# A change to a kernel

A Trainium2 kernel in raw Bass. Each change is traced through the code before it is run; then its result is given, and at the end why.

## The inputs

From the reference program:

~~~python
D_MODEL = 1024
BATCH = 1
SEQ = 2048
DEPTH = 1
CHUNK = 64
N_MIXERS = 2
N_POOL_LAYERS = (DEPTH + N_MIXERS - 1) // N_MIXERS
N_GLA_LAYERS = DEPTH // N_MIXERS
POOL_WIDTH = D_MODEL
POOL_WINDOWS = (2, 4, 8, 16)
POOL_GROUPS = len(POOL_WINDOWS)
POOL_GROUP_DIM = POOL_WIDTH // POOL_GROUPS
GLA_HEADS = 4
GLA_KEY_WIDTH = D_MODEL // 2
GLA_VALUE_WIDTH = D_MODEL
GLA_HEAD_K = GLA_KEY_WIDTH // GLA_HEADS
GLA_HEAD_V = GLA_VALUE_WIDTH // GLA_HEADS
GLA_GATE_RANK = 16
GLA_GATE_NORMALIZER = 16.0
GLA_IN_WIDTH = 2 * GLA_KEY_WIDTH + 2 * GLA_VALUE_WIDTH + GLA_GATE_RANK
RMS_EPS = 1e-6
GRID_W = 64
NA_W = D_MODEL // 2
NA_HEAD_DIM = 64
NA_HEADS = NA_W // NA_HEAD_DIM
NA_KH = 8
NA_KW = 16
ML_W = D_MODEL // 2
ML_HEADS = 4
ML_HEAD_DIM = ML_W // ML_HEADS
MIX_W = NA_W + ML_W
ML_CHUNK = 64
CONV_W = 5
EPS = 1e-6
IN_SPLITS = (NA_W,) * 4 + (ML_W,) * 5 + (ML_HEADS,) * 4
IN_W = 4 * NA_W + 5 * ML_W + 4 * ML_HEADS
_drawn_inputs = setup_inputs
def setup_inputs(seed=0):
    out = dict(first_inputs(seed))
    for name, value in second_inputs(seed + 1).items():
        if name != "x":
            out[name + "_2"] = value
    return out
def setup_inputs(seed=0):
    import zlib
    import numpy as np
    out = dict(_drawn_inputs(seed))
    spreads = {}
    factors = {'norm_w': 3.917,
     'pool_group_b': 5.295,
     'final_norm_w': 2.858,
     'b_ada_2': 4.042,
     'norm_w_2': 2.854,
     'conv_b_2': 64.0,
     'rpb_2': 8.0,
     'ml_norm_w_2': 3.64}
    for name, (base, spread) in spreads.items():
        noise = np.random.default_rng([zlib.crc32(name.encode()), seed]).standard_normal(out[name].shape)
        drawn = base * np.exp(spread * noise) if base else spread * noise
        out[name] = __import__('jax').numpy.asarray(drawn.astype(out[name].dtype))
    for name, factor in factors.items():
        out[name] = (out[name] * factor).astype(out[name].dtype)
    return out
~~~

## The kernel

This version passes the check below. Parts that the changes do not touch are left out, as marked.

~~~python
from contextlib import ExitStack
import concourse.bass as bass
from concourse import mybir
F32 = mybir.dt.float32
F32R = mybir.dt.float32r
ALU = mybir.AluOpType
ACT = mybir.ActivationFunctionType
P = 128
S = 2048
D = 1024
KT = D // P
NT = S // P
TB = 4
# ... lines 14 to 45 left out
    def sem(self, name, step=1, kind="engine"):
# ... lines 47 to 56 left out
    def dsem(self, name, kind="queue"):
        return self.sem(name, 16, kind)
    def dsems(self, name, n, kind="queue"):
# ... lines 60 to 70 left out
    def at(self, name, kb, shape, dt=F32):
        self.uid += 1
        return self.nc.alloc_sbuf_tensor_at(f"{name}_{self.uid}", list(shape), dt, offset=BASE + int(kb * 1024))
# ... lines 74 to 109 left out
class Norm:
    def __init__(self, k, hT, ident, mhalf, pairs):
        self.k, self.hT, self.ident, self.mhalf = k, hT, ident, mhalf
        self.tp = [pairs[m % 2 if m < 4 else 0] for m in range(NT)]
        early = [k.at(f"xe{i}", 96 + 4 * i, [P, D]) for i in range(4)]
        late = [k.at(f"xl{i}", (198, 202, 168)[i], [P, D]) for i in range(3)]
        self.x = [early[m % 4] if m < 12 else late[m % 3] for m in range(NT)]
        self.junk = [k.at("je", 112, [P, D]), k.at("jl", 172, [P, D])]
        self.st = k.at("nst", 206.78125, [P, NT, 3])
# ... lines 119 to 122 left out
    def load(self, e, w, m, place_read=None):
        if 4 <= m < 12:
            w.wait_ge(*self.turned.ge(2 * (m - 4) + 2))
        if m == 14:
            w.wait_ge(*place_read)
        if m == 15:
            w.wait_ge(*self.turned.ge(2 * 12 + 2))
        s, _ = self.x_in[m]
        e.dma_start(self.x[m][:], self.k.io["x"][0][m * P:(m + 1) * P, :]).then_inc(*s.inc())
    def square(self, e, w, m, place_read):
# ... lines 133 to 137 left out
        e.activation(self.junk[m >= 12][:], self.x[m][:], ACT.Square, accum_out=self.st[:, m, 0:1]).then_inc(*self.ssq.inc())
# ... lines 139 to 147 left out
    def stat(self, e, w, m):
        w.wait_ge(*self.ssq.ge(m + 1))
        e.tensor_scalar(self.st[:, m, 1:2], self.st[:, m, 0:1], 1.0 / D, EPS, ALU.mult, ALU.add).then_inc(*self.mean.inc())
# ... lines 151 to 160 left out
    def power(self, e, w, m):
        w.wait_ge(*self.mean.ge(m + 1))
        e.tensor_tensor(self.st[:, m, 2:3], self.st[:, m, 1:2], self.mhalf[:], ALU.pow).then_inc(*self.rstd.inc())
# ... lines 164 to 171 left out
class Mixer:
    def __init__(self, k, hT, banks, norm):
# ... lines 174 to 204 left out
        self.cols = [x for g in range(4) for x in (g * 256, g * 256 + P, D + g * 256, D + g * 256 + P)]
        self.order = [(4 * g + a, tb) for g in range(4) for tb in range(TB) for a in ((0, 1, 2, 3) if g else (2, 3, 0, 1))]
        self.rank = {u: u + 2 * KT if u < 2 else u + 2 * KT - 2 for u in range(16)}
        self.at = {x: n for n, x in enumerate(self.order)}
        self.bank = [n % 4 if n < 16 else (n - 16) % 5 for n in range(64)]
        self.pg = [banks[b] for b in self.bank]
        self.before = [max((p for p in range(n) if self.bank[p] == self.bank[n]), default=None) for n in range(64)]
# ... lines 212 to 231 left out
    def sp(self, e, out):
# ... lines 233 to 238 left out
        def gate_weights(g):
            w.wait_ge(*self.wp_full.ge(4 * g + 4))
            e.dma_start(self.rawg[:], self.win[:, :, D + g * 256:D + g * 256 + 256]).then_inc(*self.rawg_in.inc())
# ... lines 242 to 267 left out
        norm.load(e, w, 0)
        norm.load(e, w, 1)
        e.dma_start(self.nw[:], io["norm_w"][0].rearrange("(j p) -> p j", p=P), allow_slow_non_contiguous=True).then_inc(*self.nw_in.inc())
        e.dma_start(self.rawg[:, :, 0:P], self.win[:, :, D:D + P]).then_inc(*self.rawg_in.inc())
        e.dma_start(self.rawg[:, :, P:2 * P], self.win[:, :, D + P:D + 2 * P]).then_inc(*self.rawg2_in.inc())
        norm.load(e, w, 2)
        norm.load(e, w, 3)
        u_weights(0)
        group_w(0)
        for m in range(4, 8):
            norm.load(e, w, m)
# ... lines 279 to 281 left out
        for n, (u, tb) in enumerate(self.order):
            g, a = u // 4, u % 4
            if n < 8:
                norm.load(e, w, 8 + n, self.wp_full.ge(4))
# ... lines 286 to 300 left out
    def act(self, e, out):
# ... lines 302 to 314 left out
        def first_unit(a):
            w.wait_ge(*(self.rawg_in, self.rawg2_in)[a].ge(1))
            w.wait_ge(*self.nw_in.ge(1))
            for x in range(KT):
                e.activation(self.wu[2 + a][:, 0, x], self.rawg[:, x, a * P:(a + 1) * P], ACT.Copy,
                             scale=self.nw[:, x:x + 1]).then_inc(*self.w_hi.inc())
# ... lines 321 to 680 left out
class FirstOut:
    BANKS = (3, 4, 0, 1, 2, 5)
    def __init__(self, k, banks, mixer, ident, mhalf):
        self.k, self.mixer, self.ident, self.mhalf = k, mixer, ident, mhalf
        self.wv = k.io["pool_out_w"][0].rearrange("(k p) n -> p k n", p=P)
        self.pg, self.tp = [banks[i] for i in self.BANKS], banks[6:8]
        self.ws = [k.at(f"ws{i}", 32 * i, [P, 2, 4, D], F32R) for i in range(2)]
        self.ys = [k.at(f"ys{i}", 64 + 32 * i, [P, 2, KT, W], F32R) for i in range(2)]
        self.hr, self.xr = [k.at(f"hr{i}", 128 + 4 * i, [P, D]) for i in range(4)], k.at("xr", 144, [P, D])
        self.h1r = [k.at(f"h1{i}", 148 + 4 * i, [P, D]) for i in range(2)]
        self.A, self.B, self.fw, self.nw = k.at("A", 156, [P, D]), k.at("B", 168, [P, D]), k.at("fw", 172, [P, D]), k.at("onw", 184.25, [P, D])
        self.raw = [k.at(f"oraw{i}", 160 + 2 * i, [P, W]) for i in range(4)]
        self.tr = [k.at(f"tr{i}", 176 + 4 * i, [P, KT, P]) for i in range(2)]
        self.st = k.at("ost", 204, [P, NT, 6])
        self.raw_in, self.x_in, self.row_in = k.dsems("oraw_in", 4), k.dsem("ox_in"), k.dsem("row_in")
        self.hi, self.lo, self.full, self.added, self.scale = k.sem("o_hi"), k.sem("o_lo"), k.sem("o_full"), k.sem("added"), k.sem("scale")
# ... lines 697 to 704 left out
        self.before = {m: m - 5 for m in range(5, NT)}
    def split_to(self, n):
# ... lines 707 to 710 left out
        return self.ws[a // 4][:, 0, a % 4, sl], self.ws[a // 4][:, 1, a % 4, sl]
    def bank(self, m, c):
        return self.pg[(2 * m + c) % 6]
    def load(self, e, w, n):
        kind, a, b = self.jobs[n]
        if n >= 4:
            w.wait_ge(*self.lo.ge(n - 3))
        else:
            w.wait_ge(*self.mixer.w_lo.ge(30))
        if kind == "y":
            self.mixer.stored(w, b, a)
            src = self.k.yT[b * P:(b + 1) * P, a * W:(a + 1) * W]
        else:
            src = self.wv[:, a, b * W:(b + 1) * W]
        e.dma_start(self.raw[n % 4][:], src).then_inc(*self.raw_in[n % 4].inc())
# ... lines 726 to 739 left out
    def ahead_sp(self, e, w, n):
        for j in self.ahead[n]:
            self.load(e, w, j)
# ... lines 743 to 748 left out
    def sp(self, e, proj, gw):
        k, io, mixer = self.k, self.k.io, self.mixer
        w = Waits(e)
        def residual(m):
            if m:
                w.wait_ge(*self.added.ge(2 * m))
            e.dma_start(self.xr[:], io["x"][0][m * P:(m + 1) * P, :]).then_inc(*self.x_in.inc())
        w.wait_ge(*mixer.full.ge(64))
        residual(0)
        e.dma_start(self.A[:], k.mod[0, D:2 * D].partition_broadcast(P)).then_inc(*self.row_in.inc())
# ... lines 759 to 761 left out
        for n in self.later[0]:
            self.load(e, w, n)
        e.dma_start(self.B[:], k.mod[0, 0:D].partition_broadcast(P)).then_inc(*self.row_in.inc())
        e.dma_start(self.fw[:], io["final_norm_w"].partition_broadcast(P)).then_inc(*self.row_in.inc())
        for m in range(1, NT):
            for n in self.later[m]:
                self.load(e, w, n)
# ... lines 769 to 786 left out
    def turn_act(self, e, w, m):
        if m >= 2:
            w.wait_ge(*self.t_st[m % 2].ge(m // 2))
        elif m == 0:
            w.wait_ge(*self.scale.ge(1))
# ... lines 792 to 822 left out
    def add(self, e, w, m):
        for c in range(2):
# ... lines 825 to 829 left out
            e.tensor_tensor(self.hr[m % 4][:, sl], self.bank(m, c), self.xr[:, sl], ALU.add).then_inc(*self.added.inc())
    def average(self, e, w, m):
        w.wait_ge(*self.ssq.ge(m + 1))
        e.tensor_scalar(self.st[:, m, 1:2], self.st[:, m, 0:1], 1.0 / D, EPS, ALU.mult, ALU.add).then_inc(*self.mean.inc())
    def norm(self, e, w, m):
        w.wait_ge(*self.rstd.ge(m + 1))
        w.wait_ge(*self.row_in.ge(4))
        e.scalar_tensor_tensor(out=self.h1r[m % 2][:], in0=self.hr[m % 4][:], scalar=self.st[:, m, 2:3], in1=self.fw[:],
                               op0=ALU.mult, op1=ALU.mult).then_inc(*self.normed.inc())
    def average2(self, e, w, m):
        w.wait_ge(*self.ssq2.ge(m + 1))
        e.tensor_scalar(self.st[:, m, 4:5], self.st[:, m, 3:4], 1.0 / D, EPS, ALU.mult, ALU.add).then_inc(*self.mean2.inc())
    def modulate(self, e, w, m):
        w.wait_ge(*self.rstd2.ge(m + 1))
        w.wait_ge(*self.scale.ge(1))
        w.wait_ge(*self.normed.ge(m + 1))
        e.scalar_tensor_tensor(out=self.hr[m % 4][:], in0=self.h1r[m % 2][:], scalar=self.st[:, m, 5:6], in1=self.A[:],
                               op0=ALU.mult, op1=ALU.mult).then_inc(*self.scale.inc())
        w.wait_ge(*self.scale.last())
# ... lines 849 to 857 left out
    def dve(self, e, proj, gw):
        w = Waits(e)
        for m in range(NT):
            for n in self.later[m]:
                self.split_low(e, w, n)
            if m == 1:
                w.wait_ge(*self.row_in.ge(4))
                e.scalar_tensor_tensor(out=self.A[:], in0=self.A[:], scalar=1.0, in1=self.nw[:], op0=ALU.add, op1=ALU.mult).then_inc(*self.scale.inc())
# ... lines 866 to 883 left out
    def power(self, e, w, m):
        w.wait_ge(*self.mean.ge(m + 1))
        e.tensor_tensor(self.st[:, m, 2:3], self.st[:, m, 1:2], self.mhalf[:], ALU.pow).then_inc(*self.rstd.inc())
    def power2(self, e, w, m):
        w.wait_ge(*self.mean2.ge(m + 1))
        e.tensor_tensor(self.st[:, m, 5:6], self.st[:, m, 4:5], self.mhalf[:], ALU.pow).then_inc(*self.rstd2.inc())
# ... lines 890 to 926 left out
    def pe(self, e):
        mixer = self.mixer
        w = Waits(e)
        for m in range(NT):
# ... lines 931 to 941 left out
            for x in range(KT):
                w.wait_ge(*self.lo.ge(self.job[("y", m // 4, x)] + 1))
                w.wait_ge(*self.lo.ge(self.job[("w", x, 1)] + 1))
                for c in range(2):
                    sl = slice(c * W, (c + 1) * W)
                    t = mm3(e, self.bank(m, c), y[:, 0, x, o:o + P], y[:, 1, x, o:o + P],
                            self.ws[x // 4][:, 0, x % 4, sl], self.ws[x // 4][:, 1, x % 4, sl], x == 0, x == KT - 1)
# ... lines 949 to 952 left out
class GatedWeights:
    def __init__(self, k, out):
# ... lines 955 to 958 left out
        self.row = k.at("grow", 200, [P, D])
        self.row_in, self.raw_in, self.st = k.dsem("grow_in"), k.dsems("gw_in", 2), k.dsems("gw_st", 2, "pool")
# ... lines 961 to 966 left out
    def sp(self, e, w, m):
        k = self.k
        if m == 3:
# ... lines 970 to 972 left out
            e.dma_start(self.row[:], k.mod[0, 2 * D:3 * D].partition_broadcast(P)).then_inc(*self.row_in.inc())
# ... lines 974 to 1004 left out
PLAN = [("nz", 0), ("nz", 1), ("nz", 2), ("mk", 0), ("mk", 1), ("mk", 2), ("mk", 3), ("mq", 0), ("mq", 1), ("mq", 2),
# ... lines 1006 to 1008 left out
class Proj:
    FIRST = 5
    SLOT = (0, 1, 2, 3, 4, 0, 1, 2, 3, 0, 1, 2, 3, 4, 0, 1, 2, 3, 4, 0, 1, 2, 3, 4)
    BANKS = (0, 1, 2, 5, 3, 4, 6, 7)
    def __init__(self, k, banks, out, gw):
# ... lines 1014 to 1020 left out
        self.st = [k.at(f"st{i}", 184 + 2 * i, [P, W]) for i in range(2)]
# ... lines 1022 to 1035 left out
        work = [(PLAN[u][0], u, tb) for tb in range(TB) for u in range(self.FIRST)] + [("gates", 0, tb) for tb in range(TB)]
        for u in range(self.FIRST, len(PLAN)):
            name, j = PLAN[u]
            if name in ROW_BLOCKS:
                work += [(name, u, m) for m in range(NT) if j == 0]
            else:
                work += [(name, u, tb) for tb in range(TB)]
        self.work = work
        self.freed = {}
        for n, (name, u, tb) in enumerate(work):
# ... lines 1046 to 1049 left out
        self.prior = {u: max((x for x in range(u) if self.SLOT[x] == self.SLOT[u]), default=None) for u in range(len(PLAN))}
        jobs = [("h", 0, 0), ("h", 0, 1), ("h", 0, 2), ("h", 0, 3), ("w", 0)]
        self.early = {12: (0, 2), 13: (2, 4), 14: (4, 5)}
        self.ahead, self.after, nu = {}, {}, 5
        for n, (name, u, tb) in enumerate(work):
# ... lines 1055 to 1070 left out
            self.after[n] = (first, len(jobs))
# ... lines 1072 to 1076 left out
        for n, (name, u, tb) in enumerate(work):
# ... lines 1078 to 1083 left out
        for n, (name, u, tb) in enumerate(work):
# ... lines 1085 to 1088 left out
        self.mo0 = next(n for n, x in enumerate(work) if x[0] == "mo")
        self.row0 = [next(n for n, y in enumerate(work) if y[0] == x) for x in ROW_BLOCKS]
        self.mv0 = next(n for n, x in enumerate(work) if x[0] == "mv")
        self.g0 = g0 = self.mv0 - 1
        self.place = [n % 8 if n < g0 else (g0 + (n - g0) % 5) % 8 for n in range(len(work))]
# ... lines 1094 to 1100 left out
    def stored(self, i):
        return sum(1 for x in range(i % 2, i + 1, 2) if self.work[self.users[x]][0] != "nv")
    def v_stored(self, i):
        return sum((4, 6)[self.work[self.users[x]][2] % 2] for x in range(i % 2, i + 1, 2) if self.work[self.users[x]][0] == "nv")
    def stored_all(self, w, name):
        last = max(n for n, x in enumerate(self.work) if x[0] == name)
# ... lines 1107 to 1133 left out
    def load(self, e, w, n):
        j = self.jobs[n]
        if j[0] == "gates" or n in self.passing:
            return
        i = self.rawn[n]
        if i >= 2:
            w.wait_ge(*self.lo.ge(next(x for x, y in self.rawn.items() if y == i - 2) + 1))
        else:
            w.wait_ge(*self.out.lo.ge(48))
        r = self.raw[i % 2]
        if j[0] == "h":
            for m in range(4 * j[1], 4 * j[1] + 4):
                w.wait_ge(*self.out.t_st[m % 2].ge(m // 2 + 1))
            dst = r[:].rearrange("p k c -> p (k c)").rearrange("p (a t) -> p a t", a=2)
            src = self.hsrc[:, 2 * j[2]:2 * j[2] + 2, j[1] * W:(j[1] + 1) * W]
# ... lines 1149 to 1154 stand in the diff
            w.wait_ge(*self.lo.ge(self.job[("h", 1, x)] + 1))
        for m in range(4 * tb, 4 * tb + 4):
            w.wait_ge(*self.out.t_st[m % 2].ge(m // 2 + 1))
        src = self.hsrc[:, 2 * x:2 * x + 2, tb * W:(tb + 1) * W]
        e.dma_start(self.hraw[tb - 1][x][:], src).then_inc(*self.out.raw_in[x].inc())
    def split_high(self, e, w, n):
# ... lines 1161 to 1196 left out
    def early_sp(self, e, w, m):
        for n in range(*self.early.get(m, (0, 0))):
            self.load(e, w, n)
        if m == 15:
            self.load(e, w, self.job[("w", 1)])
# ... lines 1202 to 1214 left out
    def sp(self, e, fast, states):
        k, io, out, work = self.k, self.k.io, self.out, self.work
        w = Waits(e)
        for n, (name, u, m) in enumerate(work):
            for x in range(*self.ahead[n]):
                if x != self.job[("w", 1)]:
                    self.load(e, w, x)
# ... lines 1222 to 1228 left out
                for i in range(2):
                    w.wait_ge(*out.t_st[i].ge(8))
                e.dma_start(self.br[:], io["b_in_2"][0, 6 * W:7 * W].partition_broadcast(P)).then_inc(*self.row_in.inc())
                e.dma_start(self.wgr[:], self.win[:, :, 36 * P:36 * P + 16]).then_inc(*self.wg_in.inc())
            for x, b in ((1, 2), (2, 7)):
                if n + 4 == self.row0[x]:
# ... lines 1235 to 1242 stand in the diff
        left, right = (2 if tb == 0 else 0), (W + 2 if tb == 3 else W)
        o0 = tb * W - 2 + left
        w.wait_ge(*self.conv_step.ge(5 * i + 5))
        e.activation(ca[:, left:right], ca[:, left:right], ACT.Silu).then_inc(*self.conv_out.inc())
        w.wait_ge(*self.conv_out.last())
        e.dma_start(self.k.s[name][j * P:(j + 1) * P, o0:o0 + right - left], ca[:, left:right]).then_inc(*self.ca_st[i % 2].inc())
    def values_store(self, e, w, n):
        k, m, i = self.k, self.work[n][2], self.stage[n]
# ... lines 1251 to 1273 left out
    def act(self, e, fast, states):
# ... lines 1275 to 1277 left out
        for n, (name, u, tb) in enumerate(self.work):
# ... lines 1279 to 1322 left out
            for x in range(*self.after[n]):
# ... lines 1324 to 1328 left out
    def dve(self, e, fast, states):
# ... lines 1330 to 1332 left out
        for n, (name, u, tb) in enumerate(self.work):
# ... lines 1334 to 1377 left out
            for x in range(*self.after[n]):
# ... lines 1379 to 1381 left out
    def pool(self, e, fast, states):
# ... lines 1383 to 1385 left out
        for n, (name, u, tb) in enumerate(self.work):
# ... lines 1387 to 1407 left out
    def read_out(self, w, n):
        name = self.work[n][0]
# ... lines 1410 to 1413 left out
        elif name == "gates":
            w.wait_ge(*self.gsum.ge(self.work[n][2] + 1))
        else:
            w.wait_ge(*self.evac.ge(self.evac_at[n]))
    def pe(self, e, states):
# ... lines 1419 to 1421 left out
        for n, (name, u, tb) in enumerate(self.work):
# ... lines 1423 to 1453 left out
class Fast:
    N, ND, OUTS, SLOTS = 84, 6, 48, 10
# ... lines 1456 to 1464 left out
    def __init__(self, k, proj, states):
        self.k, self.proj, self.states = k, proj, states
        self.ws = k.dram("wsum", (3, 3, KT // 2 * P, 2, P))
# ... lines 1468 to 1482 left out
        nw = len(proj.work)
        self.nw = nw
        last = proj.place[nw - 5:]
        self.pp, self.pq, self.pr = [proj.banks[b] for b in last[0:2]], [proj.banks[b] for b in last[2:4]], proj.banks[last[4]]
# ... lines 1487 to 1501 left out
        for j in range(self.N):
# ... lines 1503 to 1505 left out
        self.at = {14 * (o // 8) + self.OUT_AT[o % 8][0]: o for o in range(self.OUTS)}
# ... lines 1507 to 1563 left out
    def sums(self, n):
        if n < 9:
            b, x = divmod(n, 3)
            return self.ws[b, x], self.columns(b, (0, 0, 1)[x], 0), self.columns(b, (1, 0, 1)[x], 1)
# ... lines 1568 to 1597 left out
    def weights_load(self, e, w, j):
# ... lines 1599 to 1604 left out
        src = self.ws[self.BLOCKS.index(name), self.ADDED.index(i), :, j0 // 2, :].rearrange("(k p) c -> p k c", p=P)
# ... lines 1606 to 1617 left out
    def weights_high(self, e, w, j):
# ... lines 1619 to 1627 left out
        e.activation(self.t[j % self.SLOTS][:, 0], self.weights_source(j), ACT.Copy, scale=-1.0 if i in (6, 7) else 1.0).then_inc(*self.t_hi.inc())
# ... lines 1629 to 1710 left out
    def sp(self, e, att):
# ... lines 1712 to 1718 left out
        for j in range(self.N):
            n, p = divmod(j, 14)
            if j + self.SLOTS < self.N:
# ... lines 1722 to 1733 left out
                    self.tokens_load(e, w, 1, i)
            att.early_sp(e, w, j)
    def act(self, e, att):
        w = Waits(e)
        self.weights_high(e, w, 4)
        for j in range(self.N):
# ... lines 1740 to 1746 stand in the diff
                w.wait_ge(*self.proj.row_step.ge(48))
                w.wait_ge(*self.o_z.ge(self.z_at[8 * (j // 14) - 1]))
                e.activation(self.part[q][:], self.pp[q], ACT.Copy).then_inc(*self.copied.inc())
            elif j in self.at:
                self.high(e, w, self.at[j])
            if j in self.late_x:
                self.tokens_high(e, w, *self.late_x[j])
    def high(self, e, w, o):
# ... lines 1755 to 1762 left out
        if name == "mz":
            e.activation(hi[:], lo[:] if o % 8 >= 4 else ps, ACT.Silu, bias=self.bias(o)).then_inc(*self.o_hi.inc())
            w.wait_ge(*self.o_hi.last())
            e.activation(hi[:], hi[:], ACT.Copy, scale=self.proj.mw[:, j:j + 1]).then_inc(*self.o_mul.inc())
# ... lines 1767 to 1802 left out
    def dve(self, e, att):
        w = Waits(e)
        self.weights_sum(e, w, 5)
        for j in range(self.N):
            n, p = divmod(j, 14)
            i, q = self.SEQ[p]
# ... lines 1809 to 1815 stand in the diff
                pass
            elif i == 2:
                w.wait_ge(*self.full.ge(j + 1))
                w.wait_ge(*self.copied.ge(2 * n + q + 1))
                e.tensor_tensor(part[:], self.pq[q], part[:], ALU.subtract).then_inc(*self.w_out.inc())
            elif i == 1:
                w.wait_ge(*self.full.ge(j + 1))
                w.wait_ge(*self.w_out.ge(4 * n + q + 1))
                e.tensor_tensor(part[:], self.pr, part[:], ALU.add).then_inc(*self.w_out.inc())
            elif self.at[j] % 8 < 4:
# ... lines 1826 to 1833 stand in the diff
                self.weights_sum(e, w, j + 6)
            if j - 1 in self.late_x:
                self.tokens_low(e, w, *self.late_x[j - 1])
            if j == 37:
                self.tokens_difference(e, w, 1)
        self.low(e, w, self.OUTS - 1)
# ... lines 1840 to 1850 left out
            e.dma_start(k.s[name + "h"][rows, ts], hi[:]).then_inc(*self.o_st[o % 3].inc())
            e.dma_start(k.s[name + "l"][rows, ts], lo[:]).then_inc(*self.o_st[o % 3].inc())
    def pool(self, e, att):
        w = Waits(e)
        for j in range(self.N):
            for o in (self.at.get(j - 1), self.at.get(j - 2)):
# ... lines 1857 to 1864 stand in the diff
        w = Waits(e)
# ... lines 1866 to 1872 stand in the diff
            elif i == 5:
                w.wait_ge(*self.o_z.ge(self.z_at[8 * n - 4 + q]))
            elif i == 2:
                w.wait_ge(*self.o_z.ge(self.z_at[8 * n - 2 + q]))
            elif i == 1:
                if q == 0 and n == 0:
# ... lines 1879 to 1893 left out
            ps = self.pr if i == 1 else (self.pp if i in (5, 3, 6) else self.pq)[q]
# ... lines 1895 to 1903 left out
    return "top" if i == 0 else "bot" if i == 7 else "mid"
class Attention:
    NP = 64
    def __init__(self, k, proj, fast, states, ident):
        self.k, self.proj, self.fast, self.states, self.ident = k, proj, fast, states, ident
        two = lambda name, a, b, shape, dt=F32: [k.at(f"{name}{i}", x, shape, dt) for i, x in enumerate((a, b))]
# ... lines 1910 to 1922 stand in the diff
        self.hd_in, self.z_in, self.vm_in, self.tab_in = k.dsems("hd_in", 2), k.dsems("z_in", 2), k.dsems("vm_in", 2), k.dsems("tab_in", 2)
        self.v_in, self.hd_0 = k.dsems("v_in", 4), k.dsem("hd_0")
        self.blocked, self.s_full, self.s_out = k.sem("blocked"), k.sem("as_full"), k.sem("s_out")
        self.raised, self.inverse, self.scaled = k.sem("raised"), k.sem("inverse"), k.sem("scaled")
        self.pt_full, self.pt_act, self.pt_dve = k.sem("pt_full"), k.sem("pt_act"), k.sem("pt_dve")
        self.o_full, self.o_out = k.sem("o_full"), k.sem("o_out")
# ... lines 1929 to 1931 left out
        self.due = {p: [] for p in range(self.NP + 3)}
# ... lines 1933 to 1942 left out
    def load(self, e, w, hp, j):
        k, b = self.k, hp % 2
        rows = slice(hp * P, (hp + 1) * P)
        if j[0] == "q":
            if hp >= 2:
                w.wait_ge(*self.s_full.ge(16 * (hp - 1)))
            cols = slice(j[2] * W, (j[2] + 1) * W)
            src = k.s[("nqh", "nql", "nkh", "nkl")[j[1]]][rows, cols]
            e.dma_start(self.hd[b][:, j[1], cols].bitcast(F32), src).then_inc(*(self.hd_in[b] if hp or j[2] else self.hd_0).inc())
        elif j[0] == "z":
            if hp >= 2:
                w.wait_ge(*self.o_out.ge(16 * (hp - 1)))
            cols = slice(j[1] * S // 2, (j[1] + 1) * S // 2)
            e.dma_start(self.zr[b][:, cols], k.s["nz"][rows, cols]).then_inc(*self.z_in[b].inc())
        elif j[0] == "v":
            if hp >= 2:
                w.wait_ge(*self.o_full.ge(16 * (hp - 1)))
            g = slice(4 * j[1], 4 * j[1] + 4)
            e.dma_start(self.vm[b][:, g], k.VM[hp, :, g]).then_inc(*self.vm_in[b].inc())
        else:
            if hp >= 2:
                w.wait_ge(*self.s_out.ge(32 * (hp - 1)))
                w.wait_ge(*self.blocked.ge(self.MASKS * (hp - 1)))
            r, y0 = slice(32 * j[1], 32 * j[1] + 32), 4 - j[1]
            for a in range(2):
                e.dma_start(self.tab[b][r, :, a, :],
                            k.Z[a, 2 * hp:2 * hp + 2, :, y0 * 40:(y0 + 12) * 40].rearrange("h c y -> c h y")).then_inc(*self.tab_in[b].inc())
    def values(self, e, w, p):
# ... lines 1971 to 1975 left out
        e.dma_start(self.vr[p % 4][0:32 * nb, :], src).then_inc(*self.v_in[p % 4].inc())
    def early_sp(self, e, w, m):
        proj, fast = self.proj, self.fast
        if m in (72, 74):
            fast.stored(w, 32)
            w.wait_ge(*fast.full.ge(m))
            for j in self.jobs:
                if j[0] == "q" and j[2] < 2 and j[1] // 2 == (m - 72) // 2:
                    self.load(e, w, 0, j)
        if m == 74:
            fast.weighed(w)
            for j in self.jobs:
                if j[0] == "t":
                    self.load(e, w, 0, j)
            fast.stored(w, 40)
            for j in self.jobs:
                if j[0] == "q" and j[2] >= 2:
                    self.load(e, w, 0, j)
        if m == 78:
# ... lines 1995 to 1997 left out
            for x in range(2):
                for j in self.jobs:
                    if j[0] == "vz"[x]:
                        self.load(e, w, 0, j)
# ... lines 2002 to 2004 left out
    def sp(self, e, w, tail):
        proj, states = self.proj, self.states
        w.wait_ge(*self.fast.full.ge(self.fast.N))
# ... lines 2008 to 2014 left out
        for p in range(self.NP + 3):
            if p + 2 < self.NP:
                self.values(e, w, p + 2)
            for hp, j in self.due[p]:
                self.load(e, w, hp, j)
            tail.early_sp(e, w, p)
    def first_pe(self, e, w):
        self.scores(e, w, 0)
        self.scores(e, w, 1)
    def first_dve(self, e, w):
        self.lower(e, w, 0)
        self.lower(e, w, 1)
# ... lines 2027 to 2034 stand in the diff
            w.wait_ge(*self.s_out.ge(n + 1))
            if n >= 8:
                w.wait_ge(*self.pt_full.ge(n - 7))
            e.activation(self.pr[n % 8][:, 0:N], self.sr[n % 4][:, 0:N], ACT.Exp, bias=self.st[:, n, 0:1], scale=-1.0,
                         accum_out=self.st[:, n, 1:2]).then_inc(*self.raised.inc())
    def act(self, e, w, tail):
        for p in range(self.NP + 3):
            if 2 <= p < self.NP:
                self.raise_e(e, w, p)
            q = p - 2
            if 0 <= q < self.NP:
                n, N = 2 * q + 1, (self.blocks(q) + 1) * P
# ... lines 2047 to 2051 left out
                e.activation(self.ptr[n % 4][:, 0:N], self.pT[1][:, 0:N], ACT.Copy).then_inc(*self.pt_act.inc())
            tail.early_act(e, w, p)
            q = p - 3
            if 0 <= q < self.NP and q % 2:
# ... lines 2056 to 2058 left out
    def lower(self, e, w, p):
# ... lines 2060 to 2062 left out
        N = nk * 40
# ... lines 2064 to 2068 left out
        for hh in range(2):
# ... lines 2070 to 2073 left out
            e.tensor_tensor_reduce(out=self.sr[n % 4][:, 0:N], in0=self.pS[n % 4][:, 0:N], in1=tab[:, hh, a, 40 * u0:40 * u0 + N],
                                   scale=-0.125, scalar=3.0e38, op0=ALU.add, op1=ALU.min,
                                   accum_out=self.st[:, n, 0:1]).then_inc(*self.s_out.inc())
    def invert(self, e, w, q):
        w.wait_ge(*self.raised.ge(2 * q + 2))
        e.reciprocal(self.st[:, 2 * q:2 * q + 2, 2], self.st[:, 2 * q:2 * q + 2, 1]).then_inc(*self.inverse.inc())
# ... lines 2080 to 2086 stand in the diff
            tail.between_dve(e, w, p)
            q = p - 2
            if 0 <= q < self.NP:
                n, N = 2 * q, (self.blocks(q) + 1) * P
                if q == 0:
                    self.fast.stored(w, self.fast.OUTS - 1)
# ... lines 2093 to 2095 left out
                e.tensor_copy(self.ptr[n % 4][:, 0:N], self.pT[0][:, 0:N]).then_inc(*self.pt_dve.inc())
            q = p - 3
            if 0 <= q < self.NP:
# ... lines 2099 to 2129 left out
    def scale(self, e, w, q):
        N = self.window(q)[1] * 40
        w.wait_ge(*self.inverse.ge(q + 1))
        w.wait_ge(*self.blocked.last())
        nb = self.blocks(q)
        for n in (2 * q, 2 * q + 1):
            rows = self.pr[n % 8][:, 0:N].rearrange("p (b c) -> p b c", b=nb)
            e.tensor_scalar(rows[:, :, 0:P], rows[:, :, 0:P], self.st[:, n, 2:3], 1.0, ALU.mult, ALU.mult).then_inc(*self.scaled.inc())
            e.tensor_scalar(self.er[n % 8][:, 0:32 * nb].rearrange("p (b c) -> p b c", b=nb), rows[:, :, P:160], self.st[:, n, 2:3], 1.0,
                            ALU.mult, ALU.mult).then_inc(*self.scaled.inc())
    def pool(self, e, w, tail):
# ... lines 2141 to 2147 stand in the diff
        hp, i, a = self.pairs[p]
        ks, nk = self.window(p)
        k0, N = (0, 24)[a], nk * 40
        b = self.hd[hp % 2]
        if hp == 0:
            w.wait_ge(*self.hd_0.ge(4))
# ... lines 2154 to 2161 left out
        for x, (q, kk) in enumerate(((0, 2), (0, 3), (1, 2))):
            for hh in range(2):
                r = slice(64 * hh, 64 * hh + 64)
                keys = b[r, kk, :].rearrange("p (r c) -> p r c", c=64)[:, ks:ks + nk, k0:k0 + 40]
                t = e.matmul(self.pS[(2 * p + hh) % 4][:, 0:N], b[r, q, (2 * i + a) * P:(2 * i + a + 1) * P], keys,
                             start=x == 0, stop=x == 2)
        t.then_inc(*self.s_full.inc())
    def pe(self, e, w, tail):
        for p in range(self.NP + 3):
            if 1 <= p and p + 1 < self.NP:
                self.scores(e, w, p + 1)
            q = p - 2
            if 0 <= q < self.NP:
# ... lines 2175 to 2177 left out
                for x in range(2):
                    n = 2 * q + x
                    probs = self.pr[n % 8]
# ... lines 2181 to 2187 left out
            if 0 <= q < self.NP:
# ... lines 2189 to 2196 left out
                for j in range(nb + 1):
                    for hh in range(2):
                        d = slice(64 * hh, 64 * hh + 64)
                        r = slice(0, P) if j < nb else slice(0, 32 * nb)
                        v = self.vm[hp % 2][:, g0 + j, a, d] if j < nb else self.vr[q % 4][r, d]
# ... lines 2202 to 2204 left out
class Gates:
# ... lines 2206 to 2222 left out
    def act(self, e, w, step):
        X, L = self.X, self.L
        if step == 1:
# ... lines 2226 to 2228 left out
            e.activation(X["em"][:], X["w"][:], ACT.Exp, scale=-1.0).then_inc(*self.pre.inc())
# ... lines 2230 to 2285 left out
            e.tensor_tensor(X["I"][:], X["nN"][:], X["b"][:], ALU.subtract).then_inc(*v.inc())
# ... lines 2287 to 2327 left out
class States:
# ... lines 2329 to 2343 left out
    def at(self, s):
        return (NT - 1 - s, 1, s) if s < NT else (s - NT, 0, s - 1)
# ... lines 2346 to 2389 left out
    def act(self, e, w, n):
        self.g.act(e, w, n - self.g0)
        s = n - self.s0
        if 0 <= s < NT:
# ... lines 2394 to 2397 left out
            e.activation(self.kT[:].rearrange("p h d -> p (h d)"), self.pT, ACT.Copy, scale=P ** -0.5).then_inc(*self.kt_out.inc())
# ... lines 2399 to 2460 left out
            else:
                w.wait_ge(*self.g.v.ge(Gates.DONE))
            for h in range(4):
                t = e.transpose(self.pT[:, h * P:(h + 1) * P], self.kC[:, h, :], self.ident[:])
            t.then_inc(*self.turned.inc())
class Tail:
# ... lines 2467 to 2476 stand in the diff
        self.CC = at2("CC", 176, 96, [P, 2, 4, P + 1])
        self.eb = [at2("eb0", 32, 34, [P, 4, P]), at2("eb1", 8, 10, [P, 4, P])]
# ... lines 2479 to 2485 stand in the diff
        b = att.last
        self.pX, self.pB, self.pA = b[2], b[4], b[7]
        assert att.numbers[1] == att.numbers[0] + 1
        self.pN = k.spread(att.numbers[0], 2)
        self.po = [b[3], b[5], b[6]]
        d2 = lambda name: k.dsems(name, 2)
# ... lines 2492 to 2503 left out
    def early_sp(self, e, w, p):
        k, att = self.k, self.att
        for x in self.due.get(p, ()):
# ... lines 2507 to 2510 left out
            for y in range(2):
                e.dma_start(self.ws[x][:, y].bitcast(F32), k.wg[y, x]).then_inc(*self.w_in.inc())
# ... lines 2513 to 2552 left out
    def early_pool(self, e, w, p):
        if p == 22:
            for d in range(2):
                s = 1 if d == 0 else -1
                e.memset(self.mask[:, d, :], 0.0).then_inc(*self.const.inc())
                w.wait_ge(*self.const.last())
                e.affine_select(out=self.mask[:, d, :], in_=self.mask[:, d, :], compare_op=ALU.is_ge, fill=NEG, base=0,
                                pattern=[[s, P]], channel_multiplier=-s).then_inc(*self.const.inc())
            e.memset(self.mhalf[:], -0.5).then_inc(*self.const.inc())
# ... lines 2562 to 2566 left out
        if p == 64:
# ... lines 2568 to 2570 left out
            self.invert(e, w, 0)
# ... lines 2572 to 2628 left out
    def x_load(self, e, w, m):
# ... lines 2630 to 2633 left out
        e.dma_start(self.xr[m % 2][:], self.k.h[m * P:(m + 1) * P, :]).then_inc(*self.x_in[m % 2].inc())
# ... lines 2635 to 2643 left out
    def mask_in(self, e, w, c, d):
# ... lines 2645 to 2647 left out
        e.tensor_tensor(self.eb[c % 2][d][:], self.nb[c % 2][:, d], self.mask[:, d:d + 1, :].to_broadcast([P, 4, P]),
# ... lines 2649 to 2744 left out
    def invert(self, e, w, c):
        w.wait_ge(*self.mom.ge(9 * c + 9))
        e.tensor_tensor(self.rs[:, c, :], self.rs[:, c, :], self.mhalf[:], ALU.pow).then_inc(*self.power.inc())
        w.wait_ge(*self.power.last())
        e.tensor_tensor(self.mb[:, c, :], self.mv[:, c, :, 0], self.rs[:, c, :], ALU.mult).then_inc(*self.power.inc())
        w.wait_ge(*self.power.last())
        e.tensor_scalar(self.mb[:, c, :], self.mb[:, c, :], -1.0, 1.0, ALU.mult, ALU.mult).then_inc(*self.power.inc())
    def normalise(self, e, w, c):
        b = self.hb[c % 2]
        w.wait_ge(*self.power.ge(3 * c + 3))
        for h in range(4):
            e.activation(b[:, h, :], b[:, h, :], ACT.Identity, bias=self.mb[:, c, h:h + 1], scale=self.rs[:, c, h:h + 1]).then_inc(*self.normal.inc())
# ... lines 2757 to 2790 left out
    def product_n(self, e, w, m, c):
# ... lines 2792 to 2799 left out
        for x in range(4):
            mm3(e, self.po[n % 3], hi[:, x], lo[:, x], self.ws[x][:, 0, sl], self.ws[x][:, 1, sl], x == 0, False)
    def product_m(self, e, w, m, c):
        n, sl = 2 * m + c, slice(c * W, (c + 1) * W)
        w.wait_ge(*self.m_lo.ge(m + 1))
        for x in range(4):
            t = mm3(e, self.po[n % 3], self.ym[:, 0, x], self.ym[:, 1, x], self.ws[4 + x][:, 0, sl], self.ws[4 + x][:, 1, sl], False, x == 3)
        t.then_inc(*self.full.inc())
    def add(self, e, w, m, c):
# ... lines 2809 to 2813 left out
        e.tensor_tensor(self.hr[m % 4][:, sl], self.po[n % 3], self.xr[m % 2][:, sl], ALU.add).then_inc(*self.added.inc())
    def square(self, e, w, m):
        w.wait_ge(*self.added.ge(2 * m + 2))
        w.wait_ge(*self.ssq.last())
        e.activation(self.junk[:], self.hr[m % 4][:], ACT.Square, accum_out=self.st[:, m, 0:1]).then_inc(*self.ssq.inc())
    def average(self, e, w, m):
        w.wait_ge(*self.ssq.ge(m + 1))
        e.tensor_scalar(self.st[:, m, 1:2], self.st[:, m, 0:1], 1.0 / D, EPS, ALU.mult, ALU.add).then_inc(*self.mean.inc())
    def root(self, e, w, m):
        w.wait_ge(*self.mean.ge(m + 1))
        e.tensor_tensor(self.st[:, m, 2:3], self.st[:, m, 1:2], self.mhalf[:, 0:1], ALU.pow).then_inc(*self.rstd.inc())
    def norm(self, e, w, m):
# ... lines 2826 to 2828 left out
        e.scalar_tensor_tensor(out=hr[:], in0=hr[:], scalar=self.st[:, m, 2:3], in1=self.fw[:], op0=ALU.mult, op1=ALU.mult).then_inc(*self.normed.inc())
    def sp(self, e, w):
        att = self.att
# ... lines 2832 to 2843 left out
        e.dma_start(self.fw[:], self.k.io["final_norm_w_2"].partition_broadcast(P)).then_inc(*self.row_in.inc())
# ... lines 2845 to 2906 left out
    def pool(self, e, w):
        w.wait_ge(*self.att.o_full.ge(64))
        e.memset(self.v1[1][:, :, P:P + 1], 1.0).then_inc(*self.const.inc())
        for r in range(NT + 1):
# ... lines 2911 to 2915 left out
            if 1 <= r < NT:
                self.gate(e, w, r)
                self.invert(e, w, r)
        self.root(e, w, NT - 1)
    def pe(self, e, w):
        att = self.att
# ... lines 2922 to 2939 left out
def whole(k):
    k.gates_out = [k.at(n, 204.75 + 0.5 * i, [P, 8, NT]) for i, n in enumerate(("wT", "uT", "eT", "mpB", "dcB"))]
    with ExitStack() as ctx:
# ... lines 2943 to 2945 left out
        ident, mhalf = k.at("ident", 207.3125, [P, P]), k.at("mhalf", 206.75, [P, 1])
        const = k.sem("const")
        first = len(k.used)
        norm = Norm(k, hT, ident, mhalf, ((banks[4], banks[7]), (banks[5], banks[6])))
        mixer = Mixer(k, hT, banks, norm)
        over = [x for x in k.used[first:] if x not in (mixer.full, mixer.y_step)]
        out = FirstOut(k, banks, mixer, ident, mhalf)
# ... lines 2953 to 2956 left out
        with k.nc.Block() as block:
# ... lines 2958 to 2966 left out
            def pool(e):
                w = Waits(e)
                make_identity(e, ident, const)
                e.memset(mhalf[:], -0.5).then_inc(*const.inc())
# ... lines 2971 to 3023 left out
def program(nc, io, out):
    k = Kernel(nc, io, out)
    k.yT = k.dram("yT", (D, S))
    k.mod = k.dram("mod", (1, 3 * D))
    k.h = k.dram("h", (S, D))
    k.hT2 = k.dram("hT2", (D, S))
# ... lines 3030 to 3036 left out
    k.wg = k.dram("wg", (2, KT, P, D))
# ... lines 3038 to 3047 left out
def kernel(**inputs):
# ... lines 3049 to 3053 left out
    for name in _INS:
        a = np.ascontiguousarray(inputs[name])
        arrays[f"in_{name}"] = a
        io[name] = nc.dram_tensor(f"in_{name}", a.shape, mybir.dt.from_np(a.dtype), kind="ExternalInput").ap()
    out = nc.dram_tensor("out", (1, S, D), F32, kind="ExternalOutput").ap()
# ... lines 3059 to 3061 left out
~~~

## The check

Each version is built for the chip and then run in the instruction-level simulator with its race detector on. The run must end, and the outputs must be finite and agree with the reference within bounds. A version can fail by a data race, a semaphore race, a deadlock, NaN or inf, wrong values, a read of memory that it has not written, or a refusal by the build. The simulator fills memory that was never written with NaN and refuses most reads of bytes that still belong to an earlier tile.

## Change 1, to the kernel above

~~~diff
--- before.py
+++ after.py
@@ -1149,6 +1149,9 @@
         else:
             dst, src = r[:], self.win[:, :, self.cols[j[1]]:self.cols[j[1]] + P]
         e.dma_start(dst, src).then_inc(*self.raw_in[i % 2].inc())
+    def loads_at(self, n):
+        at = self.row0[0] + 12
+        return [y for y in ([n] if n < at else range(at, at + 3) if n == at else [n + 2]) if y < len(self.work)]
     def pass_load(self, e, w, tb, x):
         w.wait_ge(*self.out.full.ge(NT))
         if tb == 2:
@@ -1235,8 +1238,9 @@
                     w.wait_ge(*self.row_step.ge(NT * x))
                     e.dma_start(self.br[:], io["b_in_2"][0, b * W:(b + 1) * W].partition_broadcast(P)).then_inc(*self.row_in.inc())
             states.sp(e, w, n + 1)
-            for x in range(*self.after[n]):
-                self.load(e, w, x)
+            for y in self.loads_at(n):
+                for x in range(*self.after[y]):
+                    self.load(e, w, x)
     def conv_end(self, e, w, n):
         name, u, tb = self.work[n]
         i, j, ca = self.convs[n], PLAN[u][1], self.ca[self.convs[n] % 2]
@@ -1740,7 +1744,7 @@
             i, q = self.SEQ[j % 14]
             if j + 5 < self.N:
                 self.weights_high(e, w, j + 5)
-            if j == self.N - 2:
+            if j == self.N - 4:
                 att.first_act(e, w)
             if i == 5:
                 w.wait_ge(*self.full.ge(j + 1))
@@ -1809,7 +1813,7 @@
             before = self.at.get(j - 1)
             if before is not None and before % 8 >= 4:
                 self.low(e, w, before)
-            if j == self.N - 2:
+            if j == self.N - 4:
                 att.first_dve(e, w)
             part = self.part[q]
             if i == 5:
@@ -1826,8 +1830,8 @@
                 self.low(e, w, self.at[j])
             else:
                 self.summed(e, w, self.at[j])
-            if j == self.N - 2:
-                att.invert(e, w, 0)
+            if self.N - 3 <= j < self.N - 1:
+                att.invert(e, w, j - self.N + 3)
             if j + 4 < self.N:
                 self.weights_low(e, w, j + 4)
             if j + 6 < self.N:
@@ -1857,8 +1861,8 @@
                 if o is not None and (o % 8 < 4) == (o == self.at.get(j - 1)):
                     self.store(e, w, o)
             att.early_pool(e, w, j)
-            if j == self.N - 2:
-                att.first_pool(e, w)
+            if self.N - 3 <= j < self.N - 1:
+                att.scale(e, w, j - self.N + 3)
         self.store(e, w, self.OUTS - 2)
         self.store(e, w, self.OUTS - 1)
     def pe(self, e, att):
@@ -1866,7 +1870,7 @@
         for j in range(self.N):
             n, p = divmod(j, 14)
             i, q = self.SEQ[p]
-            if j == self.N - 2:
+            if j == self.N - 4:
                 att.first_pe(e, w)
             if n == 0 and i in (5, 2):
                 self.proj.read_out(w, self.nw - 5 + (0 if i == 5 else 2) + q)
@@ -1910,13 +1914,13 @@
         self.hd, self.zr = two("hd", 64, 0, [P, 4, S], F32R), two("z", 32, 168, [P, S])
         self.tab, self.mid = two("tab", 120, 184.125, [P, 2, 2, 480]), two("mid", 135.5, 96, [P, 2, 2, 480])
         self.vm = two("vm", 40, 143, [P, 8, 2, P])
-        self.vr = [k.at(f"v{i}", 199.25 + 0.5 * i, [96, P]) for i in range(4)]
+        self.vr = [k.at(f"v{i}", 199.625 + 0.5 * i, [96, P]) for i in range(4)]
         self.sr = [k.at(f"s{i}", 48 + 1.875 * i, [P, 480]) for i in range(4)]
         self.yr = [k.at(f"y{i}", 55.5 + i, [P, 256]) for i in range(2)]
-        self.pr = [k.at(f"p{i}", (191.625 if i < 4 else 96) + 1.875 * i, [P, 480]) for i in range(8)]
+        self.pr = [k.at(f"p{i}", (127.75 if i < 4 else 96) + 1.875 * i, [P, 480]) for i in range(8)]
         self.er = [k.at(f"e{i}", 57.5 + 0.375 * i, [P, 96]) for i in range(8)]
         self.ptr = [k.at(f"pt{i}", 111 + 2 * i, [P, W]) for i in range(4)]
-        self.st = k.at("ast", 201.25, [P, 128, 3])
+        self.st = k.at("ast", 201.625, [P, 128, 3])
         places = proj.reserved + fast.places
         self.numbers, self.last = [proj.BANKS[i] for i in places], [proj.banks[i] for i in places]
         self.pS, self.pT, self.pO = self.last[0:4], self.last[4:6], self.last[6]
@@ -2027,8 +2031,6 @@
     def first_act(self, e, w):
         self.raise_e(e, w, 0)
         self.raise_e(e, w, 1)
-    def first_pool(self, e, w):
-        self.scale(e, w, 0)
     def raise_e(self, e, w, p):
         N = self.window(p)[1] * 40
         for n in (2 * p, 2 * p + 1):
@@ -2080,7 +2082,7 @@
     def dve(self, e, w, tail):
         for p in range(self.NP + 3):
             q = p - 1
-            if 1 <= q < self.NP:
+            if 2 <= q < self.NP:
                 self.invert(e, w, q)
             if 2 <= p < self.NP:
                 self.lower(e, w, p)
@@ -2141,7 +2143,7 @@
         for p in range(self.NP + 3):
             if 9 <= p % 16 < 13 and p // 16 < 3:
                 self.block(e, w, p // 16 + 1, p % 16 - 9)
-            if 1 <= p - 1 < self.NP:
+            if 2 <= p - 1 < self.NP:
                 self.scale(e, w, p - 1)
             tail.early_pool(e, w, p)
     def scores(self, e, w, p):
@@ -2467,10 +2469,10 @@
     def __init__(self, k, att, ident):
         self.k, self.att, self.ident = k, att, ident
         at2 = lambda name, a, b, shape, dt=F32: [k.at(f"{name}{i}", x, shape, dt) for i, x in enumerate((a, b))]
-        self.ws = [k.at(f"tws{x}", (151, 159, 64, 72, 80, 88, 128, 40)[x], [P, 2, D], F32R) for x in range(KT)]
-        self.fw = k.at("tfw", 188.25, [P, D])
+        self.ws = [k.at(f"tws{x}", (151, 159, 64, 72, 80, 88, 191.625, 40)[x], [P, 2, D], F32R) for x in range(KT)]
+        self.fw = k.at("tfw", 128, [P, D])
         self.raw = at2("traw", 121, 116, [P, W])
-        self.mask, self.mhalf = k.at("mask", 203.0625, [P, 2, P]), k.at("tmhalf", 203, [P, 4])
+        self.mask, self.mhalf = k.at("mask", 203.1875, [P, 2, P]), k.at("tmhalf", 203.125, [P, 4])
         self.kC = at2("kC", 136, 0, [P, 4, 2 * P])
         self.q, self.o, self.z = at2("q", 38, 22, [P, 4, P]), at2("o", 140, 26, [P, 4, P]), at2("mz", 125, 28, [P, 4, P])
         self.nb, self.v1 = at2("nb", 180.0625, 4, [P, 2, 4, P]), at2("v1", 61.5, 100.03125, [P, 4, P + 1])
@@ -2479,7 +2481,7 @@
         self.ib = [at2("ib0", 12, 36, [P, 4, P]), at2("ib1", 14, 16, [P, 4, P])]
         self.hb, self.yb, self.ym = at2("hb", 18, 20, [P, 4, P]), k.at("yb", 24, [P, 4, P]), k.at("ym", 48, [P, 2, 4, P], F32R)
         self.yn = [[k.at(f"yn{i}{x}", ((119, 123), (172, 174))[i][x], [P, 4, P], F32R) for x in range(2)] for i in range(2)]
-        self.xr, self.junk = at2("txr", 192.25, 196.25, [P, D]), k.at("junk", 168, [P, D])
+        self.xr, self.junk = at2("txr", 132, 136, [P, D]), k.at("junk", 168, [P, D])
         self.hr = [k.at(f"thr{i}", (104, 108, 112, 184.25)[i], [P, D]) for i in range(4)]
         self.rd, self.bn, self.mv = k.at("rd", 52, [P, NT, 2, 4]), k.at("bn", 52.5, [P, NT, 4, 6]), k.at("mv", 54, [P, NT, 4, 2])
         self.rs, self.mb, self.st = k.at("rs", 54.5, [P, NT, 4]), k.at("mb", 54.75, [P, NT, 4]), k.at("tst", 55, [P, NT, 3])
~~~

### Trace

1. The hunks, in the diff's order.
 - `Proj.loads_at(n)` is new. The SP loop of `Proj` issues the `after` loads of `loads_at(n)` in place of those of `n`. This touches `raw`, `raw_in` and `lo`.
 - `Fast.act`: `att.first_act` moves from j = 82 to j = 80 (N = 84).
 - `Fast.dve`: `att.first_dve` moves to j = 80. `att.invert(0)` runs at j = 81 and `att.invert(1)` at j = 82.
 - `Fast.pool`: `att.scale(0)` runs at j = 81 and `att.scale(1)` at j = 82. `first_pool` goes.
 - `Fast.pe`: `att.first_pe` moves to j = 80.
 - `Attention`: `vr` goes to 199.625, `pr[0..3]` to 127.75 and `st` to 201.625. The steady loops of invert and scale begin at q = 2.
 - `Tail`: `ws[6]` goes from 128 to 191.625, `fw` from 188.25 to 128, `mask` to 203.1875, `mhalf` to 203.125, and `xr` from (192.25, 196.25) to (132, 136).

2. `loads_at` by hand, with `at = row0[0] + 12`. For n = at − 1 it gives [at − 1]. For n = at it gives at, at + 1, at + 2. For n = at + 1 it gives at + 3. For n = len − 3 it gives len − 1, and for n = len − 2 and len − 1 it gives nothing. Every index comes exactly once and in rising order, so no load is lost or doubled.

3. Can the earlier loads form a cycle? Each load waits for `lo` of the raw job two before it: `w.wait_ge(*self.lo.ge(next(x ... if y == i - 2) + 1))`. SP now stands up to two units ahead of the engines that split. The job tables and the `ahead` ranges (lines 1055 to 1070) are left out, so it cannot be read whether an SP instruction of n + 1 feeds that split. This remains a small open risk.

4. The early pair in `Fast`. At j = 80 PE issues `scores(0)` and `scores(1)`, which wait for `hd_0` ≥ 4. Those loads are issued in `early_sp` at m = 72 and 74, before j = 80. DVE's `lower` waits for the scores, and ACT's `raise_e` waits for `s_out`. `invert(0)` at j = 81 waits for `raised` ≥ 2 and `invert(1)` at j = 82 for `raised` ≥ 4; ACT makes both at j = 80. `scale(0)` and `scale(1)` wait for `inverse` ≥ 1 and ≥ 2. On these printed waits the order is consistent. The place of the early `block` calls on Pool is not printed.

5. Are counts kept? `inverse` was raised once for q = 0 and then from the loop for q = 1. Now both come early and the loop begins at 2, on both DVE and Pool. q = 0 and q = 1 are each done once, and `inverse.ge(q + 1)` keeps its meaning.

6. The Attention spaces, in KiB. `tab[0]` is 2·2·480·4 = 7680 bytes, so 120 to 127.5. `pr[0..3]` takes 4 × 1.875 = 7.5, so 127.75 to 135.25. `mid[0]` is 135.5 to 143 and `vm[1]` 143 to 151. `tab[1]` ends at 191.625. `vr` is 199.625 to 201.625. `st` is 1536 bytes, 201.625 to 203.125. Then `mhalf` takes 16 bytes at 203.125, and `mask` takes 1 KiB from 203.1875 to 204.1875. `ws[6]` takes 2·1024·4 = 8 KiB, 191.625 to 199.625, and ends exactly where `vr` begins. Among the attention tensors nothing collides.

7. What did `Fast` hold at 127.75 to 135.25 at j = 80, when `raise_e` writes `pr[0..3]`? Its placements (lines 1468 to 1563) are left out, so this stays unsettled.

8. The Tail spaces. `fw` is 4 KiB, 128 to 132. `xr[0]` is 132 to 136. `xr[1]` is 1024·4 = 4096 bytes, 136 to 140. The unchanged neighbour is `self.kC = at2("kC", 136, 0, [P, 4, 2 * P])`. Its size is 4·256·4 = 4096 bytes, so `kC[0]` is 136 to 140. The two tensors cover exactly the same bytes. Before the change `ws[6]` ended at 136 and `xr` lay at 192.25 to 200.25, so they were apart. The space freed at 128 is 8 KiB, while `fw` and the two `xr` need 12 KiB.

9. Are their lives apart in time? `x_load` does `e.dma_start(self.xr[m % 2][:], self.k.h[...])` for every m, so `xr[1]` is filled for m = 1, 3, ..., 15. It is read by `add`: `self.po[n % 3], self.xr[m % 2][:, sl]`. `kC` is a pair beside `nb[c % 2]`, `eb[c % 2]` and `hb[c % 2]`, which are used by chunk parity, so `kC[0]` appears to serve chunks 0, 2, 4 and so on. Its load and read lines are left out.

10. A middle trip, chunk 2 against block 1. `add(1)` needs the output products of block 1, whose `ym` comes from chunk 1 after normalising. The Pool loop runs `for r in range(NT + 1)` with `gate(r)` and `invert(r)`, which places chunk work and the output of earlier chunks in one pipeline. So `xr[1]` must hold block 1 until after chunk 1 is finished, while `kC[0]` is to be filled for chunk 2 ahead of its own use. The first trip is similar: `xr[1]` for m = 1 is a prefetch, and `kC[0]` holds chunk 0. On the last trip, `kC[0]` for chunk 14 meets `xr[1]` for m = 13 and 15.

11. Could an unseen wait separate them? The diff changes no wait in `Tail`. Those waits were written for `xr` and `kC` at separate addresses, so an `x_load` needs only the previous reader of `xr[1]`, and a `kC` load only the previous reader of `kC[0]`. To be safe, the `kC[0]` load of chunk 2 would have to follow `add(1)`, and `x_load(3)` would have to follow chunk 2's last read of `kC[0]`. Both loads are DMAs, and the Trainium skill's page on DMA says that two DMAs are not ordered by sharing a queue; only a wait for the completion semaphore orders them. The exact lines (2630 to 2633) are not printed, but an accidental double order in every trip is improbable.

12. A second overlap follows from the same move. `xr[0]` at 132 to 136 and `fw` at 128 to 132 lie on `pr[0..3]` (127.75 to 135.25), and `xr[0]` on the start of `mid[0]` (135.5). `Attention` reads `pr` until its last pairs. The old `ws[6]` at 128 could not be loaded before `mid[0]` was free only from 135.5 on. The waits for `fw` and `x_load` were written for old places over `tab[1]` and old `pr`; the latter must wait for the last use of `pr`, so that part can close. `mid[0]` is last used at head pair 2, earlier than that. `ws[6]` now covers old `pr`'s place, which nothing uses any more.

13. Weighing. The counts of the early attention pair and of `loads_at` close. The fault that stands is `xr[1]` and `kC[0]` on the same 4 KiB, both refilled throughout the tail with no order between them. The race detector should report this as two unordered accesses. Wrong values would be its consequence, met later. A deadlock from the earlier loads or a clash with `Fast` at 127.75 is only possible. The forecast is a data race in the tail.

Verdict before the run: it fails with a data race (chance of passing: 8 in 100).

### Result

The version failed with a data race.

~~~text
RaceCondition: Single-core race (core 0)
WRITE(kC0_437_14046) without proper synchronization with prior op WRITE(txr1_468_14077) that updates gw_in0_165 to 144, but this WRITE only waited on gw_in0_165 >= 128. Both are SDMA packets (numbered per (queue, engine) ring, over the whole run, in the order their producers registered them): prior is packets on HWDGE queue of SP (qSPDynamicHW) engines 0,1,2,3,4,5,6,7,8,9,10,11,12,13,14,15 (#606 on engine 0); current is packets on HWDGE queue of SP (qSPDynamicHW) engines 0,1,2,3,4,5,6,7,8,9,10,11,12,13,14,15 (#612 on engine 0): same ring (engine 0), but no packet from #606 up to (not including [cut]
Prior Instruction I-14368 :  SP DMACopy out=[dt.float32@txr1_468_14077_set:[[1024, 128], [1, 1024]]] in=[dt.float32@h_set+131072:[[1024, 128], [1, 1024]]] queue=qSPDynamicHW mode=Copy oob_is_err=True cce_op=AluOpType.bypass single_packet=False ant_dge_precooked=True  update:S[gw_in0_165]+=16
Current Instruction I-14380 :  SP DMACopy out=[dt.float32@kC0_437_14046_set:[[1024, 128], [256, 4], [1, 256]]] in=[dt.float32@mk_set+512:[[2048, 128], [262144, 4], [1, 256]]] queue=qSPDynamicHW mode=Copy oob_is_err=True cce_op=AluOpType.bypass single_packet=False ant_dge_precooked=True  update:S[rawg2_in_69]+=16
~~~

## Trying a fix

Step 8 found this fault. The message pairs `kC0_437` with `txr1_468`: the `xr[1]` load of block 1 (h offset 131072) raises `gw_in0_165` to 144, while the `kC[0]` refill waited only for 128. A repair must give `xr[1]` separate bytes.

~~~diff
--- before.py
+++ after.py
@@ -2482,5 +2482,5 @@
         self.hb, self.yb, self.ym = at2("hb", 18, 20, [P, 4, P]), k.at("yb", 24, [P, 4, P]), k.at("ym", 48, [P, 2, 4, P], F32R)
         self.yn = [[k.at(f"yn{i}{x}", ((119, 123), (172, 174))[i][x], [P, 4, P], F32R) for x in range(2)] for i in range(2)]
-        self.xr, self.junk = at2("txr", 132, 136, [P, D]), k.at("junk", 168, [P, D])
+        self.xr, self.junk = at2("txr", 132, 142, [P, D]), k.at("junk", 168, [P, D])
         self.hr = [k.at(f"thr{i}", (104, 108, 112, 184.25)[i], [P, D]) for i in range(4)]
         self.rd, self.bn, self.mv = k.at("rd", 52, [P, NT, 2, 4]), k.at("bn", 52.5, [P, NT, 4, 6]), k.at("mv", 54, [P, NT, 4, 2])
~~~

`xr[1]` now takes 142 to 146, between `o[0]`, ending at 142, and `ws[0]`, starting at 151; no printed tail tensor meets it. It covers the end of `mid[0]` and `vm[1]` groups 0 to 2. The failed run raised nothing between `xr[1]` and earlier `kC[0]` reads, so `x_load(1)` likely follows attention. An unseen wait too weak for `vm[1]`, or an unprinted tensor there, is the remaining risk. Chance of passing: 83 in 100.

The patched version passed the check.

The run confirms that `xr[1]` at 142 to 146 removes the reported race and that no other shows; the patched version was not run on a chip. It cures the fault and gives up no part of the change. That `x_load(1)` follows attention was a guess at left-out lines. "A repair must give `xr[1]` separate bytes" is too strong: waits that keep the two uses apart might also serve, untried.

## Why change 1 failed

The rule is in the Trainium skill's page on DMA: sharing a queue does not put an earlier DMA's write before a later DMA's read or write; a wait for the first one's full completion count does. In the passing kernel `xr` lay apart from `kC`, so no such wait was needed.

A chip could give wrong values: the two writes may land in either order, and one 4 KiB range cannot hold both operands while both are needed. That `add(1)` still needs the block then is likely; the waits that would show it are not printed.

The trace in hindsight. Step 8 decided it, with the exact byte ranges; step 11 gave the DMA rule. Step 9 is false in "`kC[0]` appears to serve chunks 0, 2, 4": a `kC` buffer is 2·128 columns, and the reported load starts at column 512, so it holds chunks 4 and 5. Step 10 is false for the same reason in "filled for chunk 2" and "`kC[0]` for chunk 14": by parity of pairs chunks 2, 3, 14 and 15 go to `kC[1]`. Step 11 repeats it in "the `kC[0]` load of chunk 2" and in "chunk 2's last read of `kC[0]`".

Steps 3 and 7 rested on left-out lines, and steps 9 to 12 guessed at unprinted waits. The patched version keeps both doubtful changes, and also the overlaps of `fw` and `xr[0]` in step 12, so the simulator finds no fault there.

To carry over. When tensors move to fixed SBUF offsets, compare each new byte range with every tensor alive at the same time, the unmoved ones included; where two DMA destinations share bytes, look for waits, direct or through other engines, that put the second load after the first one's full completion count and after the last read of its data.
